# A change to a kernel

A Trainium2 kernel in raw Bass. Each change is traced through the code before it is run; then its result is given, and at the end why.

## The inputs

From the reference program:

~~~python
D_MODEL = 1024
BATCH = 1
SEQ = 256
DEPTH = 1
N_MIXERS = 3
CONF_CONV_WIDTH = 31
POOL_WINDOWS = (2, 4, 8, 16)
POOL_GROUPS = len(POOL_WINDOWS)
POOL_GROUP_DIM = D_MODEL // POOL_GROUPS
SHORT_CONV_WIDTH = 3
FFN_CONV_WIDTH = 3
D_FF = 2816
RMS_EPS = 1e-6
LN_EPS = 1e-5
N_A = (DEPTH + N_MIXERS - 1) // N_MIXERS
N_B = (DEPTH + N_MIXERS - 2) // N_MIXERS
N_C = (DEPTH + N_MIXERS - 3) // N_MIXERS
DEPTH_2 = 2
CHUNK = 64
N_MEM = 256
HEAD_DIM = 64
MIX_WIDTH = (D_MODEL * 3) // 4
N_MIX_HEADS = MIX_WIDTH // HEAD_DIM
MEM_WIDTH = D_MODEL - MIX_WIDTH
N_MEM_HEADS = MEM_WIDTH // HEAD_DIM
DECAY_LORA = 64
AAA_LORA = 64
GATE_LORA = 128
Q_BLOCK = 128
N_MIXERS_2 = 2
N_RWKV = (DEPTH_2 + 1) // 2
N_SB = DEPTH_2 // 2
ALPHA = (2 * DEPTH_2) ** 0.25
BETA = (8 * DEPTH_2) ** -0.25
LNX_EPS = 64e-5
RWKV_SHIFT = 3 * MIX_WIDTH + DECAY_LORA + AAA_LORA + GATE_LORA
RWKV_IN = RWKV_SHIFT + MEM_WIDTH
SB_IN = 3 * MIX_WIDTH + MEM_WIDTH
_drawn_inputs = setup_inputs
def setup_inputs(seed=0):
    out = dict(first_inputs(seed))
    for name, value in second_inputs(seed + 1).items():
        if name != "x":
            out[name + "_2"] = value
    return out
def setup_inputs(seed=0):
    import zlib
    import numpy as np
    out = dict(_drawn_inputs(seed))
    spreads = {}
    factors = {'norm_pre_mix': 3.3,
     'norm_post_mix': 3.123,
     'norm_post_ffn': 3.879,
     'a_pw1_b': 7.69,
     'a_dw_b': 4.049,
     'a_ln_g': 2.985,
     'a_ln_b': 8.0,
     'a_pw2_b': 5.195,
     'f_dw_b': 6.976,
     'rwkv_w_up_2': 8.0,
     'rwkv_k_k_2': 4.919,
     'rwkv_k_a_2': 2.982,
     'rwkv_lnx_g_2': 8.0,
     'rwkv_lnx_b_2': 8.0}
    for name, (base, spread) in spreads.items():
        noise = np.random.default_rng([zlib.crc32(name.encode()), seed]).standard_normal(out[name].shape)
        drawn = base * np.exp(spread * noise) if base else spread * noise
        out[name] = __import__('jax').numpy.asarray(drawn.astype(out[name].dtype))
    for name, factor in factors.items():
        out[name] = (out[name] * factor).astype(out[name].dtype)
    return out
~~~

## The kernel

This version passes the check below. Parts that the changes do not touch are left out, as marked.

~~~python
import math
from contextlib import ExitStack
import concourse.bass as bass
from concourse import mybir
F32 = mybir.dt.float32
F32R = mybir.dt.float32r
ALU = mybir.AluOpType
ACT = mybir.ActivationFunctionType
AX_X = mybir.AxisListType.X
P = 128
SEQ, D, DFF = 256, 1024, 2816
NT = SEQ // P
# ... lines 13 to 18 left out
C = 768
MT6 = C // P
HD = 64
# ... lines 22 to 39 left out
        self.sem, self.total, self.count, self.todo = sem, 0, {}, []
# ... lines 41 to 46 left out
    def up(self, name):
        assert self.todo and self.todo[0] == name, (self.todo[:1], name)
        self.todo.pop(0)
        return self.sem
    def at(self, name):
        return self.count[name]
class Steps:
    def __init__(self, sem):
        self.sem, self.n = sem, 0
# ... lines 56 to 62 left out
class Ring:
# ... lines 64 to 78 left out
    def split_hi(self, act, g):
        act.wait_ge(self.loaded[g % 2], self.load_no[g])
        if g >= 2:
            act.wait_ge(self.used, g - 1)
        act.activation(self.parts[:, g % 2, 0], self.raw[:, g % 2], ACT.Copy).then_inc(self.hi_done, 1)
# ... lines 84 to 94 left out
    pe.matmul(out, lhs[0], rhs[0], start=start, stop=False)
    pe.matmul(out, lhs[0], rhs[1], start=False, stop=False)
    return pe.matmul(out, lhs[1], rhs[0], start=False, stop=stop)
# ... lines 98 to 109 left out
    first, at = {}, 0
# ... lines 111 to 116 left out
    def up(name, w, cols):
        first[name] = len(ring_a)
        v = w.rearrange("(k p) n -> p k n", p=P)
        for ranges in cols:
            at, dmas = 0, []
            for a, b in ranges:
                dmas.append(((at, at + KD * (b - a)), ("p (k n) -> p k n", {"k": KD}), v[:, :, a:b]))
                at += KD * (b - a)
            ring_a.append(dmas)
# ... lines 126 to 153 left out
def build_program(nc, A, out):
    with ExitStack() as ctx:
# ... lines 156 to 182 left out
        ps = ctx.enter_context(nc.psum_tensor("ps", [P, 8, 512], F32))
# ... lines 184 to 222 left out
        pe_out, pe_in = signal("pe_out"), signal("pe_in")
        act_out, dve_out = signal("act_out"), signal("dve_out")
        pool_out = signal("pool_out")
# ... lines 226 to 230 left out
        def rms_root(act, t, src, junk, total, root):
            act_steps.step(act, act.activation(junk, src, ACT.Square, accum_out=stats[:, t, total:total + 1]))
            act.activation(stats[:, t, root:root + 1], stats[:, t, total:total + 1], ACT.Sqrt, bias=eps[:, 0:1],
                           scale=1.0 / D).then_inc(root_done[t], 1)
# ... lines 235 to 281 left out
        def tokens_act(act, i, t, yb, norm):
# ... lines 283 to 288 left out
            act.activation(actT[:, 0, 4:KD, w], src[:, 4:KD], ACT.Copy).then_inc(token_hi[t], 1)
# ... lines 290 to 351 left out
        def whole_act(act):
            for h, ks in enumerate(QUADS):
                act.wait_ge(token_turned[1], h + 1)
                act.activation(actT[:, 0, ks, SECOND], turned_tok[:, 1, ks], ACT.Copy).then_inc(token_hi[1], 1)
# ... lines 356 to 374 left out
        def first_block():
# ... lines 376 to 425 left out
            def mod_take(act, i):
# ... lines 427 to 429 left out
                act.activation(modp[:, i % 2], ps[:, mod_bank(i), 0:MOD_COLS], ACT.Copy).then_inc(mod_taken, 1)
# ... lines 431 to 470 left out
            with nc.Block() as block:
                @block.sync
                def _(sp):
# ... lines 474 to 498 left out
                    sp.dma_start(gate_m[:], A["mod_b"][0, 2 * D:3 * D].partition_broadcast(P)).then_inc(gates_loaded, 16)
                    sp.dma_start(gate_f[:], A["mod_b"][0, 5 * D:6 * D].partition_broadcast(P)).then_inc(gates_loaded, 16)
# ... lines 501 to 558 left out
                def _(act):
# ... lines 560 to 586 left out
                    for j in range(KD):
                        ring_a.split_hi(act, g_pw1 + j + 1)
                        if j == 4:
                            act.wait_ge(mem_loaded, 16)
                            act.activation(mem_parts[:, 0], mem_raw, ACT.Copy).then_inc(mem_hi, 1)
# ... lines 592 to 638 left out
                    for t in range(NT):
# ... lines 640 to 645 left out
                        act.activation(actT[:, 0, 0:4, w], hT[:, 0:4, w], ACT.Copy).then_inc(h_hi[t], 1)
# ... lines 647 to 774 left out
                def _(dve):
# ... lines 776 to 818 left out
                    def normal(q):
# ... lines 820 to 822 left out
                        dve.tensor_tensor(conv[:, pair], conv[:, pair],
                                          rstd.unsqueeze(1).to_broadcast([P, 2, SEQ]), ALU.mult).then_inc(normal_done, 1)
# ... lines 825 to 883 left out
        def ffn_stage(name, conv, norm, hand, next_a, next_b, take):
# ... lines 885 to 944 left out
            def split_a(act, dve, q, j):
                if act is not None:
                    act.wait_ge(ring_a.loaded[q], j * 32 + (la[q] + 32))
                    act.wait_ge(ring_a.used, count(sa, q, j, 2))
                    act.activation(a_parts[:, q, 0], a_raw[:, q], ACT.Copy).then_inc(ring_a.hi_done, 1)
# ... lines 950 to 953 left out
            def split_b(act, lo, q, j):
                if act is not None:
# ... lines 956 to 960 left out
                    act.activation(b_of(q, j)[:, 0], b_raw[:, q], ACT.Copy).then_inc(ring_b.hi_done, 1)
# ... lines 962 to 1000 left out
            def tile_conv(dve, q, j):
# ... lines 1002 to 1004 left out
                for back in (1, 2):
                    for buf, src, half in ((cg, gate, 0), (cu, up, NF)):
                        w = col_at("f_dw_w", (2 - back) * 2 * NF + half + q, j)
                        if back == 2:
                            dve.wait_ge(f_step, j * (2 * per) + (n + (1 if half == 0 else 2)))
# ... lines 1010 to 1101 left out
            def _(act):
# ... lines 1103 to 1142 left out
                if conv:
# ... lines 1144 to 1148 left out
                    def root(t):
                        act.wait_ge(stat_out[t], 1)
                        act.activation(stats[:, t, 9:10], stats[:, t, 8:9], ACT.Sqrt, bias=eps[:, 0:1],
                                       scale=1.0 / D).then_inc(std_out[t], 1)
# ... lines 1153 to 1158 left out
                    act.activation(actT[:, 0, :, FIRST], turned_tok[:, 0], ACT.Copy).then_inc(token_hi[0], 1)
# ... lines 1160 to 1316 left out
        def mem_probsT_act(act, probsT):
            act.wait_ge(mem_pe.sem, mem_pe.at("probsT"))
            act.activation(probsT[:, 0:4], turned[:, 0:4], ACT.Copy).then_inc(mem_act.up("probsT"), 1)
        def mem_hi_act(act):
            act.wait_ge(mem_pe.sem, mem_pe.at("out"))
            act.activation(actT[:, 0, 6:8], ps[:, 6:8, 0:SEQ], ACT.Copy).then_inc(mem_act.up("hi"), 1)
# ... lines 1323 to 1343 left out
        def rwkv_stages(take):
            z, mqT, lora, g_up, SIG, CUM, Av, KK, BON = carve(
                (20, SEQ), (2, SEQ), (C,), (C,), (MT6, SEQ), (MT6, SEQ), (MT6, SEQ), (MT6, SEQ), (MT6, SEQ))
            R, K, V = (z[:, MT6 * i:MT6 * (i + 1)] for i in range(3))
# ... lines 1348 to 1352 left out
            level_mask = [mk[:, l] for l in range(6)]
            pair_mask, below, upto = mk[:, 6], mk[:, 7], mk[:, 8]
# ... lines 1355 to 1383 left out
            def _(sp):
                for g in range(g0 + 2, g0 + 12 + 2):
                    ring_a.load(sp, g)
                    if g == g0 + 2:
                        sp.dma_start(lora[0:HD], A["rwkv_w_up_2"][0]).then_inc(lora_loaded, 16)
                        sp.dma_start(lora[HD:P], A["rwkv_a_up_2"][0]).then_inc(lora_loaded, 16)
# ... lines 1390 to 1482 left out
            def _(act):
                def take_out(c):
                    ring_a.wait_used(act, g0 + c)
                    if c == queries:
                        act.activation(mqT, chunk_bank(c), ACT.Copy, scale=HD ** -0.5)\
                           .then_inc(mem_act.up("queries"), 1)
                    for n, m in enumerate(RWKV_TILES[c]):
                        act.activation(z[:, m], chunk_bank(c)[:, n], ACT.Copy, scale=one_minus_mu[:, m:m + 1])\
                           .then_inc(act_out.up(("z", m)), 1)
                def next_hi(c):
                    ring_a.split_hi(act, g0 + c)
# ... lines 1494 to 1504 left out
                act.activation(low[0:HD], low[0:HD], ACT.Tanh).then_inc(norm_act.up("low"), 1)
# ... lines 1506 to 1518 left out
                for m in range(MT6):
                    ins = act.activation(BON[:, m], K[:, m], ACT.Square, scale=col("k_k", m))
# ... lines 1521 to 1526 left out
                act.activation(wide.rearrange("p t m (h d) -> p (t m h) d", h=2),
                               norm_inv.unsqueeze(2).to_broadcast([P, NT * NH, HD]), ACT.Copy)\
# ... lines 1529 to 1553 left out
            def _(dve):
# ... lines 1555 to 1595 left out
                for m in range(MT6):
                    ins = dve.scalar_tensor_tensor(key[:, m], K[:, m], col("k_k", m), sum_of[m], ALU.mult, ALU.mult)
# ... lines 1598 to 1600 left out
                dve.tensor_tensor(K, K, BON, ALU.mult).then_inc(norm_dve.up("k"), 1)
# ... lines 1602 to 1619 left out
                for m in range(MT6):
                    ins = dve.scalar_tensor_tensor(BON[:, m], R[:, m], col("r_k", m), K[:, m], ALU.mult, ALU.mult)
                ins.then_inc(norm_dve.up("rk"), 1)
                dve.wait_ge(norm_dve.sem, norm_dve.at("rk"))
                dve.tensor_tensor(K, K, Winv, ALU.mult).then_inc(norm_dve.up("kb"), 1)
                dve.wait_ge(norm_act.sem, norm_act.at("W"))
                dve.tensor_tensor(R, R, CUM, ALU.mult).then_inc(norm_dve.up("rw"), 1)
# ... lines 1627 to 1632 left out
            pairs = [mk[:, i, 0:HD] for i in range(10)]
            return (R, K, V, SIG, Av, BON, CUM, KK, lowg, g_up, w_end, pairs[0:6], *pairs[6:10], used)
        def rwkv_core(R, K, V, Q, BB, BON, CUM, KK, lowg, g_up, w_end, level_mask, pair_mask, below, upto, ident2,
                      used, hand, got_norm):
            yb, = carve((NT, D))
# ... lines 1638 to 1646 left out
            H6 = MT6
            Vt, Qt = (CUM.rearrange("p m t -> p (m t)")[:, i * C:(i + 1) * C] for i in range(2))
            Kt, Bt = (KK.rearrange("p m t -> p (m t)")[:, i * C:(i + 1) * C] for i in range(2))
            tok = (Vt, Qt, Kt, Bt)
# ... lines 1651 to 1655 left out
            LkV, S = piece(free, 2, H6, HD), piece(free + C, H6, HD)
            Z, LT, M0, M1, U, SQ = (piece(used + i * C, 2, H6, HD) for i in range(6))
            M = (M0, M1)
            O = piece(used + 6 * C, MT6, 2, HD)
            assert used + 7 * C <= arena_words and C + H6 * HD <= 2 * SEQ + C
            Dm = gate_m[:, 0:C].rearrange("p (a b c) -> p a b c", a=2, b=H6)
            DT = gate_f[:, 0:C].rearrange("p (a b c) -> p a b c", a=2, b=H6)
            A1 = Z
            Oh = O.rearrange("p m a d -> p (m a) d")
            hs = [small[:, 64 + 12 * i:76 + 12 * i] for i in range(4)]
            half = [slice(0, HD), slice(HD, P)]
            twos, sixes = (ps[:, b:b + 2, :].rearrange("p b n -> p (b n)") for b in (0, 6))
            def turned_pair(i):
                b = 2 if i == 3 else 6
# ... lines 1670 to 1675 stand in the diff
                return slice(T * P + c * CHUNK, T * P + (c + 1) * CHUNK)
            def head(mm, p):
                return slice((2 * mm + p) * HD, (2 * mm + p + 1) * HD)
            def first_chunk(T, c):
                return T == 0 and c == 0
            def last_chunk(T, c):
                return T == NT - 1 and c == 1
# ... lines 1683 to 1693 stand in the diff
                    pe_names += both(("Z", l), T) + (both("LkV", T) if l == 1 else [("tr", T, TURN_AT[l])] if l in TURN_AT else [])
                    act_names += both(("Z", l), T) + (both("LkV", T) if l == 1 else [("tok", T, TURN_AT[l])] if l in TURN_AT else [])
# ... lines 1696 to 1702 stand in the diff
                        dve_names += {1: [("cen", 0)], 2: [("var", 0)], 3: [("inv", 0), ("normal", 0)]}.get(l, [])
                pe_names += [e for n in ("A1", "U0", "Lrk", "Lrb") for e in both(n, T)] + [("G", T)]
                act_names += both("A1", T) + both("U0", T) + [("G", T)] + ([("hi", 0)] if T else [])
                dve_names += [("y", 0), ("yg", 0)] if T else []
                dve_names += [(n, T, p) for p in range(2) for n in ("Lrk", "Lrb")] + ([("lo", 0)] if T else [])
                for c in range(2):
                    if not first_chunk(T, c):
                        pe_names += both(("U", c), T) + both(("RS", c), T)
                        act_names += both(("RS", c), T)
                        dve_names += both(("U", c), T)
                    if not last_chunk(T, c):
                        pe_names += [(("S", c), T)]
                        dve_names += ([] if first_chunk(T, c) else [(("S1", c), T)]) + [(("S", c), T)]
                pe_names += both("O", T)
                dve_names += both("O", T)
            pe_names += [("nt", 1)]
            act_names += [("sq", 1), ("std", 1), ("ln", 1, 0), ("ln", 1, 1), ("hi", 1, 0), ("hi", 1, 1)]
            dve_names += [(n, 1) for n in ("sum", "mean", "cen", "var", "inv", "normal")]
            dve_names += [(n, 1, g) for g in range(2) for n in ("y", "yg")] + [("lo", 1, g) for g in range(2)]
            pe_out.events(pe_names)
            act_out.events(act_names)
            dve_out.events(dve_names)
            pool_out.events(pool_names)
            def split_hi(act, c):
                act.wait_ge(ring_a.loaded[(gw + c) % 2], ring_a.load_no[gw + c])
                if c >= 3:
                    act.wait_ge(ring_a.used, gw + c - 2)
                act.activation(parts_of(c, 0), a_raw[:, (gw + c) % 2], ACT.Copy).then_inc(ring_a.hi_done, 1)
# ... lines 1731 to 1735 left out
            def _(sp):
                for g in range(gw + 2, gw + 5):
                    ring_a.load(sp, g)
                sp.wait_ge(dve_out.sem, dve_out.at(("Lrb", 1, 1)))
                sp.wait_ge(pool_out.sem, pool_out.at((("M", 5), 1, 1)))
# ... lines 1741 to 1744 left out
            def _(pe):
# ... lines 1746 to 1748 left out
                    for m in range(MT6):
                        ins = pe.transpose(two[:, m * P:(m + 1) * P], O[:, m], ident[:])
                    ins.then_inc(pe_out.up(("nt", T)), 1)
                def tokens_turned(T, i):
                    two = turned_pair(i)
# ... lines 1754 to 1782 stand in the diff
                    for l in LV:
# ... lines 1784 to 1797 stand in the diff
                            if l < 5:
                                pe.wait_ge(act_out.sem, act_out.at(("LkV", T, 1) if l == 2 else ("tok", T, 1)))
                            tokens_turned(T, TURN_AT[l])
                        if T and l == 4:
                            pe.wait_ge(act_out.sem, act_out.at(("tok", T, 2)))
                            norm_turn(0)
                        for p in range(2):
# ... lines 1805 to 1828 stand in the diff
                                        start=True, stop=True)
# ... lines 1830 to 1837 stand in the diff
                                              Vt[half[c], head(mm, p)], start=mm == 0, stop=False,
                                              skip_group_check=True)
                    for p in range(2):
                        for mm in range(H6):
                            for c in range(2):
                                pe.matmul(bank(3 + 2 * p)[half[c], mm], M0[half[c], p, mm], Vt[half[c], head(mm, p)],
                                          start=mm == 0, stop=False, skip_group_check=True)
                    for c in range(2):
                        if not first_chunk(T, c):
                            pe.wait_ge(act_out.sem, act_out.at(("U0", T, 1)))
                            pe.wait_ge(dve_out.sem, dve_out.at((("S", 0), T) if c else (("S", 1), T - 1)))
                            for mm in range(H6):
                                for p in range(2):
                                    ins = pe.matmul(bank(6 + p)[half[c], mm], A1[half[p], c, mm], S[half[p], mm, :],
                                                    start=True, stop=True)
                                    if mm == H6 - 1:
                                        ins.then_inc(pe_out.up((("U", c), T, p)), 1)
                            pe.wait_ge(act_out.sem, act_out.at((("RS", 0), T, 1) if c and T else ("G", T)))
                            for mm in range(H6):
                                for p in range(2):
                                    ins = pe.matmul(bank(p)[half[c], mm], R[half[p], mm, chunk(T, c)],
                                                    S[half[p], mm, :], start=True, stop=True)
                                    if mm == H6 - 1:
                                        ins.then_inc(pe_out.up((("RS", c), T, p)), 1)
                        if not last_chunk(T, c):
                            if first_chunk(T, c):
                                pe.wait_ge(act_out.sem, act_out.at(("U0", T, 1)))
                            else:
                                pe.wait_ge(dve_out.sem, dve_out.at((("U", c), T, 1)))
                            for mm in range(H6):
                                for p in range(2):
                                    ins = pe.matmul(bank(2 + 2 * c)[half[p], mm], Bt[half[c], head(mm, p)],
                                                    U[half[c], p, mm], start=False, stop=True,
                                                    skip_group_check=True)
                            ins.then_inc(pe_out.up((("S", c), T)), 1)
                    pe.wait_ge(dve_out.sem, dve_out.at((("U", 1), T, 1)))
                    for p in range(2):
                        for mm in range(H6):
                            for c in range(2):
                                ins = pe.matmul(bank(3 + 2 * p)[half[c], mm], M1[half[c], p, mm], U[half[c], p, mm],
# ... lines 1878 to 1902 left out
                down(2, BLOCKS[3:]).then_inc(ring_a.used, 1)
                turn_tokens(pe, hand, 0)
                down(3, BLOCKS[3:]).then_inc(ring_a.used, 1)
                keep_busy(pe, 14)
            @block.scalar
# ... lines 1908 to 1914 stand in the diff
                                   ACT.Square).then_inc(act_out.up(("sq", T)), 1)
                def std(T):
                    act.wait_ge(dve_out.sem, dve_out.at(("var", T)))
                    act.activation(hs[2], hs[1], ACT.Sqrt, bias=eps[:, 2:3], scale=1.0 / HD)\
                        .then_inc(act_out.up(("std", T)), 1)
# ... lines 1920 to 1927 left out
                for T in range(NT):
                    for p in range(2):
                        act.wait_ge(pe_out.sem, pe_out.at(("LbT", T, p)))
                        if T:
                            act.wait_ge(pool_out.sem, pool_out.at((("M", 5), 0, p)))
                        act.activation(LT[:, p], bank(p), ACT.Copy).then_inc(act_out.up(("LT", T, p)), 1)
                    token_side(T, 0)
                    for l in LV:
                        for p in range(2):
                            act.wait_ge(pe_out.sem, pe_out.at((("Z", l), T, p)))
                            act.activation(Z[:, p], bank(p), ACT.Copy).then_inc(act_out.up((("Z", l), T, p)), 1)
                        if l == 1:
                            for p in range(2):
                                act.wait_ge(pe_out.sem, pe_out.at(("LkV", T, p)))
                                act.activation(LkV[:, p], bank(6 + p), ACT.Copy)\
# ... lines 1943 to 1950 stand in the diff
                            std(0)
                        elif T and l == 4:
                            affine_out(0, range(TRI))
                        elif T and l == 5:
                            affine_out(0, range(TRI, MT6), ("ln", 0))
                    for c in range(2):
                        act.wait_ge(pe_out.sem, pe_out.at(("A1", T, c)))
                        act.activation(A1[:, c], bank(c), ACT.Copy).then_inc(act_out.up(("A1", T, c)), 1)
                    for p in range(2):
                        act.wait_ge(pe_out.sem, pe_out.at(("U0", T, p)))
                        act.activation(U[:, p], bank(6 + p), ACT.Copy).then_inc(act_out.up(("U0", T, p)), 1)
                    act.wait_ge(pe_out.sem, pe_out.at(("G", T)))
                    act.activation(K[:, :, half_of[T]], twos[:, 0:C].rearrange("p (m t) -> p m t", m=MT6), ACT.Copy)\
                        .then_inc(act_out.up(("G", T)), 1)
                    if T:
                        act.wait_ge(dve_out.sem, dve_out.at(("yg", 0)))
# ... lines 1967 to 1973 stand in the diff
                                act.wait_ge(pe_out.sem, pe_out.at((("RS", c), T, p)))
                                if T == 0:
# ... lines 1976 to 1981 stand in the diff
                    affine_out(1, range(TRI * g, TRI * g + TRI), ("ln", 1, g))
                for g in range(2):
                    ms = slice(TRI * g, TRI * g + TRI)
                    act.wait_ge(dve_out.sem, dve_out.at(("yg", 1, g)))
                    act.activation(actT[:, 0, ms, half_of[1]], V[:, ms, half_of[1]], ACT.Copy)\
                        .then_inc(act_out.up(("hi", 1, g)), 1)
                split_hi(act, 3)
                split_hi(act, 4)
                norm_act_side(act, hand, yb, 1.0, norm)
            @block.gpsimd
            def _(pool):
                for T in range(NT):
                    for p in range(2):
# ... lines 1995 to 2003 stand in the diff
                        for p in range(2):
                            if l > 2:
                                pool.wait_ge(pe_out.sem, pe_out.at((("Z", l - 2), T, p)))
                            pool.tensor_tensor(M[l % 2][:, p], LT[:, p], bmask(level_mask[l]),
                                               ALU.mult).then_inc(pool_out.up((("M", l), T, p)), 1)
            @block.vector
            def _(dve):
                wide = lambda s: s.unsqueeze(2).to_broadcast([P, NH, HD])
                def norm_sum(T):
# ... lines 2013 to 2015 left out
                    dve.tensor_scalar(hs[0], hs[0], 1.0 / HD, None, ALU.mult).then_inc(dve_out.up(("mean", T)), 1)
# ... lines 2017 to 2028 left out
                def gated(ms, T, ln, gate, y, yg):
# ... lines 2030 to 2034 left out
                    dve.tensor_tensor(v, v, K[:, ms, half_of[T]], ALU.mult).then_inc(dve_out.up(yg), 1)
# ... lines 2036 to 2045 left out
                dve.memset(O[0:CHUNK], 0.0).then_inc(dve_out.up("zero"), 1)
                for T in range(NT):
                    for p in range(2):
                        dve.wait_ge(pe_out.sem, pe_out.at(("Lb", T, p)))
                        dve.tensor_tensor(Dm[:, p], bank(2 + p), bmask(pair_mask), ALU.mult)\
                            .then_inc(dve_out.up(("D1", T, p)), 1)
# ... lines 2052 to 2079 stand in the diff
                        elif T and l == 2:
                            norm_var(0)
                        elif T and l == 3:
                            norm_scale(0)
                    if T:
                        gated(slice(0, MT6), 0, ("ln", 0), ("G", 0), ("y", 0), ("yg", 0))
                    for p in range(2):
                        for name, b, dst in (("Lrk", 2, M0), ("Lrb", 4, M1)):
                            dve.wait_ge(pe_out.sem, pe_out.at((name, T, p)))
                            dve.tensor_tensor(dst[:, p], bank(b + p), bmask(upto), ALU.mult)\
# ... lines 2090 to 2093 left out
                    for c in range(2):
                        rc = half[c]
                        if not first_chunk(T, c):
                            dve.wait_ge(act_out.sem, act_out.at(("U0", T, 1)))
                            for p in range(2):
                                dve.wait_ge(pe_out.sem, pe_out.at((("U", c), T, p)))
                                dve.tensor_tensor(U[rc, p], U[rc, p], bank(6 + p)[rc], ALU.add)\
                                    .then_inc(dve_out.up((("U", c), T, p)), 1)
                        if not last_chunk(T, c):
                            dve.wait_ge(pe_out.sem, pe_out.at((("S", c), T)))
                            w = w_end[:, :, 2 * T + c:2 * T + c + 1].to_broadcast([P, H6, HD])
                            if first_chunk(T, c):
                                ins = dve.tensor_tensor(S, bank(2), w, ALU.mult)
                            else:
                                dve.tensor_tensor(S, S, bank(2 + 2 * c), ALU.add)\
# ... lines 2109 to 2113 left out
                    for p in range(2):
                        dve.wait_ge(pe_out.sem, pe_out.at(("O", T, p)))
                        dve.tensor_tensor(O[:, :, p], O[:, :, p], bank(3 + 2 * p), ALU.add)\
# ... lines 2117 to 2136 left out
        def stick_stages(take, hand, got_norm):
            W = SEQ + P
            QT, KT, Vt, mqT, sg, kp, later, attT, probs, probsT, mix = carve(
                (MT6, SEQ), (MT6, SEQ), (NT, C), (2, SEQ), (2, 2, W), (2, 2, W), (2, 2, W), (2, 2, W),
                (2 * NMH, NMEM), (2 * NMH, SEQ), (6, SEQ))
            yb, = carve((NT, D))
# ... lines 2143 to 2149 left out
            bank = lambda c: (c - 1) % 2 if c else 4
# ... lines 2151 to 2162 left out
            pool_out.events([("sg", m) for m in range(MT6)])
# ... lines 2164 to 2173 left out
            def _(pool):
# ... lines 2175 to 2182 left out
                for m in range(MT6):
                    pool.wait_ge(act_out.sem, act_out.at(("sig", m)))
                    diag = sg[:, m % 2, :, P:W]
                    for p in range(2):
                        d = diag[:, p].rearrange("p (a s) -> p a s", a=2)
                        ins = pool.tensor_tensor(d, d, before.unsqueeze(1).to_broadcast([P, 2, P]), ALU.mult)
                    ins.then_inc(pool_out.up(("sg", m)), 1)
            @block.tensor
            def _(pe):
                def project(c, n):
                    g = g0 + c
                    for k in range(KD):
                        if c == 0 and n == 0:
                            wait_tokens(pe, k, got)
                        out_ = ps[:, bank(c), n * SEQ:(n + 1) * SEQ]
# ... lines 2198 to 2206 left out
                def scores(m):
# ... lines 2208 to 2210 left out
                    for p in range(2):
                        r = slice(p * HD, p * HD + HD)
# ... lines 2213 to 2226 left out
                def mixed(m):
                    pe.wait_ge(act_out.sem, act_out.at(("attT", m)))
                    pe.wait_ge(act_out.sem, act_out.at(("in", v_at[m // 2])))
                    for p in range(2):
                        r, h = slice(p * HD, p * HD + HD), 2 * m + p
                        v = [Vt[:, t, h * HD:(h + 1) * HD] for t in range(NT)]
# ... lines 2233 to 2308 left out
            def _(act):
# ... lines 2310 to 2331 left out
                def mix_hi(k, src):
                    act.activation(actT[:, 0, k:k + 2], src, ACT.Copy).then_inc(act_out.up(("hi", k)), 1)
# ... lines 2334 to 2337 left out
                def split_hi(c):
                    act.wait_ge(ring_a.loaded[(gw + c) % 2], ring_a.load_no[gw + c])
                    if c > 2:
                        act.wait_ge(ring_a.used, gw + (2 if c == 3 else 1))
                    act.activation(parts_of(c, 0), a_raw[:, (gw + c) % 2], ACT.Copy).then_inc(ring_a.hi_done, 1)
                take[0](act)
                for c in range(1, 11):
# ... lines 2345 to 2347 left out
                    elif c == 5:
# ... lines 2349 to 2351 left out
                        act.activation(mix[:, 4:6], ps[:, 6:8, 0:SEQ], ACT.Copy).then_inc(mem_act.up("hi"), 1)
# ... lines 2353 to 2388 left out
            def _(dve):
                def attention(m):
# ... lines 2391 to 2408 left out
                    dve.wait_ge(pool_out.sem, pool_out.at(("sg", m)))
# ... lines 2410 to 2499 left out
~~~

## The check

Each version is built for the chip and then run in the instruction-level simulator with its race detector on. The run must end, and the outputs must be finite and agree with the reference within bounds. A version can fail by a data race, a semaphore race, a deadlock, NaN or inf, wrong values, a read of memory that it has not written, or a refusal by the build. The simulator fills memory that was never written with NaN and refuses most reads of bytes that still belong to an earlier tile.

## Change 1, to the kernel above

~~~diff
--- before.py
+++ after.py
@@ -1670,6 +1670,8 @@
                 return ps[:, b:b + 2, :].rearrange("p b n -> p (b n)")
             def bank(b):
                 return ps[:, b, 0:H6 * HD].rearrange("p (m t) -> p m t", m=H6)
+            def margins(p):
+                return ps[:, 3 * p:3 * p + 3, H6 * HD:512].rearrange("p a (b t) -> p a b t", b=2)
             def bmask(m):
                 return m.unsqueeze(1).to_broadcast([P, H6, HD])
             def chunk(T, c):
@@ -1683,11 +1685,11 @@
             pe_names, act_names, dve_names, pool_names = [], [], ["zero"], []
             both = lambda name, T: [(name, T, 0), (name, T, 1)]
             for T in range(NT):
-                pe_names += [e for n in ("LbT", "Lb", "LkT") for e in both(n, T)] + [("tr", T, 0)]
+                pe_names += [e for n in ("LbT", "Lb", "LbTs", "LkT") for e in both(n, T)] + [("tr", T, 0)]
                 act_names += both("LT", T) + [("tok", T, 0)]
-                dve_names += [(n, T, p) for p in range(2) for n in ("D1", ("D", 0))]
-                dve_names += both("LkT", T) + [("DT1", T, 1), (("DT", 0), T, 1)]
-                pool_names += both(("M", 1), T) + [("DT1", T, 0), (("DT", 0), T, 0)]
+                dve_names += [(n, T, p) for p in range(2) for n in ("D1", ("D", 0), "DT1")]
+                dve_names += [(("DT", 0), T, 1)] + both("LkT", T)
+                pool_names += both(("M", 1), T) + [(("DT", 0), T, 0)]
                 if T:
                     dve_names += [("sum", 0), ("mean", 0)]
                 for l in LV:
@@ -1696,7 +1698,7 @@
                     if T and l == 4:
                         pe_names += [("nt", 0)]
                     pe_names += [(n, T, p) for p in range(2) for n in ((("dD", l), ("dDT", l)) if l < 5 else (("dDT", l),))]
-                    dve_names += [(n, T, p) for p in range(2) for n in ((("D", l), ("DT", l)) if l < 5 else (("DT", l),))]
+                    dve_names += (both(("D", l), T) if l < 5 else []) + both(("DT", l), T)
                     pool_names += both(("M", l), T) if l > 1 else []
                     if T:
                         act_names += {2: [("sq", 0)], 3: [("std", 0)], 5: [("ln", 0)]}.get(l, [])
@@ -1754,29 +1756,45 @@
                     for m in range(MT6):
                         ins = pe.transpose(two[:, m * P:(m + 1) * P], (V, Q, K, BB)[i][:, m, half_of[T]], ident[:])
                     ins.then_inc(pe_out.up(("tr", T, i)), 1)
-                def products(T, name, b, lhs, rhs):
+                def products(T, name, out, lhs, rhs, crossed=False):
                     for mm in range(H6):
                         for p in range(2):
                             for c in range(2):
-                                ins = pe.matmul(bank(b + p)[half[c], mm], lhs[half[p], mm, chunk(T, c)],
+                                ins = pe.matmul(out(p, mm)[half[1 - c if crossed else c]], lhs[half[p], mm, chunk(T, c)],
                                                 rhs[half[p], mm, chunk(T, c)], start=True, stop=True)
                             if mm == H6 - 1:
                                 ins.then_inc(pe_out.up((name, T, p)), 1)
-                def squares(p, b, lhs, rhs):
+                def in_banks(b):
+                    return lambda p, mm: bank(b + p)[:, mm]
+                def in_margins(p, mm):
+                    return margins(p)[:, mm // 2, mm % 2]
+                def across(p, b, lhs, rhs, away):
                     for mm in range(H6):
                         for c in range(2):
-                            ins = pe.matmul(bank(b)[half[c], mm], lhs[half[c], p, mm], rhs[half[c], p, mm],
+                            frm = half[1 - c if away else c]
+                            ins = pe.matmul(bank(b)[half[c if away else 1 - c], mm], lhs[frm, p, mm], rhs[frm, p, mm],
                                             start=True, stop=True)
                     return ins
+                def increments(p, T, l):
+                    for mm in range(H6):
+                        for c in range(2):
+                            at = half[1 - c]
+                            d = pe.matmul(bank(2 + p)[half[c], mm], DT[at, p, mm], Z[at, p, mm],
+                                          start=True, stop=True) if l < 5 else None
+                            dt = pe.matmul(bank(4 + p)[at, mm], Z[at, p, mm], DT[at, p, mm], start=True, stop=True)
+                    if l < 5:
+                        d.then_inc(pe_out.up((("dD", l), T, p)), 1)
+                    dt.then_inc(pe_out.up((("dDT", l), T, p)), 1)
                 for T in range(NT):
                     if T:
                         pe.wait_ge(act_out.sem, act_out.at((("RS", 1), 0, 1)))
-                    products(T, "LbT", 0, BB, Q)
+                    products(T, "LbT", in_banks(0), BB, Q)
                     if T:
                         pe.wait_ge(dve_out.sem, dve_out.at((("S", 1), 0)))
                         pe.wait_ge(dve_out.sem, dve_out.at(("O", 0, 1)))
-                    products(T, "Lb", 2, Q, BB)
-                    products(T, "LkT", 4, K, Q)
+                    products(T, "Lb", in_banks(2), Q, BB)
+                    products(T, "LbTs", in_banks(4), BB, Q, crossed=True)
+                    products(T, "LkT", in_margins, K, Q)
                     if T == 0:
                         pe.wait_ge(mem_dve.sem, mem_dve.at("lo"))
                     tokens_turned(T, 0)
@@ -1784,14 +1802,14 @@
                         for p in range(2):
                             pe.wait_ge(pool_out.sem, pool_out.at((("M", l), T, p)))
                             pe.wait_ge(dve_out.sem, dve_out.at((("D", l - 1), T, p)))
-                            squares(p, p, M[l % 2], Dm).then_inc(pe_out.up((("Z", l), T, p)), 1)
+                            across(p, p, M[l % 2], Dm, False).then_inc(pe_out.up((("Z", l), T, p)), 1)
                         if l == 1:
                             pe.wait_ge(act_out.sem, act_out.at(("tok", T, 0)))
                             for p in range(2):
                                 pe.wait_ge(dve_out.sem, dve_out.at(("LkT", T, p)))
                                 for mm in range(H6):
                                     for c in range(2):
-                                        ins = pe.matmul(bank(6 + p)[half[c], mm], U[half[c], p, mm],
+                                        ins = pe.matmul(bank(6 + p)[half[1 - c], mm], U[half[c], p, mm],
                                                         Vt[half[c], head(mm, p)], start=True, stop=True)
                                 ins.then_inc(pe_out.up(("LkV", T, p)), 1)
                         elif l in TURN_AT:
@@ -1805,24 +1823,24 @@
                             pe.wait_ge(act_out.sem, act_out.at((("Z", l), T, p)))
                             made = dve_out if l > 1 or p else pool_out
                             pe.wait_ge(made.sem, made.at((("DT", l - 1), T, p)))
-                            if l < 5:
-                                squares(p, 2 + p, DT, Z).then_inc(pe_out.up((("dD", l), T, p)), 1)
-                            squares(p, 4 + p, Z, DT).then_inc(pe_out.up((("dDT", l), T, p)), 1)
+                            increments(p, T, l)
                     for p in range(2):
                         pe.wait_ge(dve_out.sem, dve_out.at((("DT", 5), T, p)))
-                    for c in range(2):
-                        for mm in range(H6):
+                    for mm in range(H6):
+                        for c in range(2):
+                            at = half[1 - c]
                             for p in range(2):
-                                ins = pe.matmul(bank(c)[half[p], mm], Qt[half[c], head(mm, p)], DT[half[c], p, mm],
+                                ins = pe.matmul(bank(c)[half[p], mm], Qt[at, head(mm, p)], DT[at, p, mm],
                                                 start=True, stop=True)
-                        ins.then_inc(pe_out.up(("A1", T, c)), 1)
+                            if mm == H6 - 1:
+                                ins.then_inc(pe_out.up(("A1", T, c)), 1)
                     pe.wait_ge(act_out.sem, act_out.at(("tok", T, 3)))
                     if T:
                         pe.wait_ge(act_out.sem, act_out.at(("ln", 0)))
                     for p in range(2):
-                        squares(p, 6 + p, DT, LkV).then_inc(pe_out.up(("U0", T, p)), 1)
-                    products(T, "Lrk", 2, K, R)
-                    products(T, "Lrb", 4, BB, R)
+                        across(p, 6 + p, DT, LkV, True).then_inc(pe_out.up(("U0", T, p)), 1)
+                    products(T, "Lrk", in_banks(2), K, R)
+                    products(T, "Lrb", in_banks(4), BB, R)
                     pe.wait_ge(act_out.sem, act_out.at(("A1", T, 1)))
                     for m in range(MT6):
                         ins = pe.matmul(twos[:, m * P:(m + 1) * P], g_up[:, m * P:(m + 1) * P], lowg[:, half_of[T]],
@@ -1830,8 +1848,8 @@
                     ins.then_inc(pe_out.up(("G", T)), 1)
                     for p in range(2):
                         pe.wait_ge(dve_out.sem, dve_out.at(("Lrb", T, p)))
-                    for c in range(2):
-                        for mm in range(H6):
+                    for mm in range(H6):
+                        for c in range(2):
                             for p in range(2):
                                 if not last_chunk(T, c):
                                     pe.matmul(bank(2 + 2 * c)[half[p], mm], Kt[half[c], head(mm, p)],
@@ -1908,7 +1926,12 @@
             def _(act):
                 def token_side(T, i):
                     act.wait_ge(pe_out.sem, pe_out.at(("tr", T, i)))
-                    act.activation(tok[i], turned_pair(i)[:, 0:C], ACT.Copy).then_inc(act_out.up(("tok", T, i)), 1)
+                    if i == 1:
+                        act.activation(Qt[half[1]], turned_pair(i)[half[0], 0:C], ACT.Copy)
+                        ins = act.activation(Qt[half[0]], turned_pair(i)[half[1], 0:C], ACT.Copy)
+                    else:
+                        ins = act.activation(tok[i], turned_pair(i)[:, 0:C], ACT.Copy)
+                    ins.then_inc(act_out.up(("tok", T, i)), 1)
                 def square(T):
                     act.wait_ge(dve_out.sem, dve_out.at(("cen", T)))
                     act.activation(SQ.rearrange("p a b c -> p (a b c)"), O.rearrange("p m a d -> p (m a d)"),
@@ -1943,8 +1966,8 @@
                                     .then_inc(act_out.up(("LkV", T, p)), 1)
                         elif l in TURN_AT:
                             token_side(T, TURN_AT[l])
-                        if T == 0 and l in (1, 4):
-                            split_hi(act, l // 4)
+                        if T == 0 and l == 4:
+                            split_hi(act, 0)
                         if T and l == 2:
                             square(0)
                         elif T and l == 3:
@@ -1967,7 +1990,7 @@
                         act.activation(actT[:, 0, 0:MT6, half_of[0]], V[:, :, half_of[0]], ACT.Copy)\
                             .then_inc(act_out.up(("hi", 0)), 1)
                     else:
-                        split_hi(act, 2)
+                        split_hi(act, 1)
                     for c in range(2):
                         if not first_chunk(T, c):
                             for p in range(2):
@@ -1976,6 +1999,8 @@
                                     act.wait_ge(dve_out.sem, dve_out.at("zero"))
                                 act.activation(O[half[c], :, p], bank(p)[half[c]], ACT.Copy)\
                                     .then_inc(act_out.up((("RS", c), T, p)), 1)
+                    if T == 0:
+                        split_hi(act, 2)
                 square(1)
                 std(1)
                 for g in range(2):
@@ -1995,9 +2020,7 @@
                         pool.wait_ge(act_out.sem, act_out.at(("LT", T, p)))
                         pool.tensor_tensor(M[1][:, p], LT[:, p], bmask(level_mask[1]),
                                            ALU.mult).then_inc(pool_out.up((("M", 1), T, p)), 1)
-                    pool.tensor_tensor(DT[:, 0], LT[:, 0], bmask(level_mask[0]), ALU.mult)\
-                        .then_inc(pool_out.up(("DT1", T, 0)), 1)
-                    pool.wait_ge(pool_out.sem, pool_out.at(("DT1", T, 0)))
+                    pool.wait_ge(dve_out.sem, dve_out.at(("DT1", T, 0)))
                     pool.tensor_tensor(DT[:, 0], DT[:, 0], bmask(ident2), ALU.add)\
                         .then_inc(pool_out.up((("DT", 0), T, 0)), 1)
                     for l in LV[1:]:
@@ -2052,28 +2075,30 @@
                         dve.wait_ge(dve_out.sem, dve_out.at(("D1", T, p)))
                         dve.tensor_tensor(Dm[:, p], Dm[:, p], bmask(ident2), ALU.add)\
                             .then_inc(dve_out.up((("D", 0), T, p)), 1)
-                    for p in range(2):
-                        dve.wait_ge(pe_out.sem, pe_out.at(("LkT", T, p)))
-                        dve.tensor_tensor(U[:, p], bank(4 + p), bmask(below), ALU.mult)\
-                            .then_inc(dve_out.up(("LkT", T, p)), 1)
-                    dve.wait_ge(act_out.sem, act_out.at(("LT", T, 1)))
-                    dve.tensor_tensor(DT[:, 1], LT[:, 1], bmask(level_mask[0]), ALU.mult)\
-                        .then_inc(dve_out.up(("DT1", T, 1)), 1)
+                        dve.wait_ge(pe_out.sem, pe_out.at(("LbTs", T, p)))
+                        dve.tensor_tensor(DT[:, p], bank(4 + p), bmask(level_mask[0]), ALU.mult)\
+                            .then_inc(dve_out.up(("DT1", T, p)), 1)
                     dve.wait_ge(dve_out.sem, dve_out.at(("DT1", T, 1)))
                     dve.tensor_tensor(DT[:, 1], DT[:, 1], bmask(ident2), ALU.add)\
                         .then_inc(dve_out.up((("DT", 0), T, 1)), 1)
+                    for p in range(2):
+                        dve.wait_ge(pe_out.sem, pe_out.at(("LkT", T, p)))
+                        dve.tensor_tensor(U[:, p].rearrange("p (a b) t -> p a b t", b=2), margins(p),
+                                          below.unsqueeze(1).unsqueeze(1).to_broadcast([P, 3, 2, HD]), ALU.mult)\
+                            .then_inc(dve_out.up(("LkT", T, p)), 1)
                     if T:
                         norm_sum(0)
                     for l in LV:
-                        for p in range(2):
-                            if l < 5:
+                        if l < 5:
+                            for p in range(2):
                                 dve.wait_ge(pe_out.sem, pe_out.at((("dD", l), T, p)))
                                 dve.tensor_tensor(Dm[:, p], Dm[:, p], bank(2 + p), ALU.add)\
                                     .then_inc(dve_out.up((("D", l), T, p)), 1)
+                        for p in range(2):
                             dve.wait_ge(pe_out.sem, pe_out.at((("dDT", l), T, p)))
                             dve.tensor_tensor(DT[:, p], DT[:, p], bank(4 + p), ALU.add)\
                                 .then_inc(dve_out.up((("DT", l), T, p)), 1)
-                        if T == 0 and l == 2:
+                        if T == 0 and l == 5:
                             split_lo(dve, 0)
                         elif T and l == 1:
                             norm_centre(0)
~~~

### Trace

1. The diff, in order.
- New `margins(p)`: columns 384:512 of PSUM banks 3p..3p+2, so banks 0-2 for p=0 and 3-5 for p=1.
- Event lists: `LbTs` added for PE; `DT1` moves wholly to DVE; D and DT events regrouped.
- PE: `products` takes an output function; `LbTs` goes crossed to banks 4,5; `LkT` goes to the margins; `across` and `increments` replace `squares`; the LkV output is crossed; A1 and the Kt loop are reordered.
- ACT: `Qt` is written with its halves swapped; `split_hi` calls move.
- Pool: waits for DVE's `DT1`, then adds the identity.
- DVE: `DT` comes from bank(4+p); `LkT` is read from the margins; D loop before DT loop; `split_lo(dve, 0)` moves to l=5.

2. Event order. PE at the start of T issues LbT, Lb, LbTs, LkT for p=0,1, then tr 0, which matches the list. DVE does D1, D0, DT1 for p=0, the same for p=1, then (DT,0) for p=1, then LkT twice; the list reads `for n in ("D1", ("D", 0), "DT1")`, then `(("DT", 0), T, 1)`, then `both("LkT", T)`. Pool does M1 twice, then (DT,0,p=0). `increments(p, T, l)` raises dD, then dDT, for each p; the list has the same. DVE in the level loop has D for both p and then DT for both p, also equal. A1 rises at mm=5, c=0 and then c=1. The `up` asserts hold.

3. Do the crossed halves agree? LbTs of chunk c lands in half[1-c], so DT is crossed. Z comes from `across(..., False)`: source half[c], output half[1-c], crossed. In `increments`, at = half[1-c]: d reads DT[at] and Z[at] and writes half[c], so Dm stays uncrossed; dt stays in at. LkV writes half[1-c]. U0 with away=True reads half[1-c] and writes half[c], uncrossed. A1 reads `Qt[at]`; `Qt[half[1]]` is filled from turned half[0]. The algebra closes, given masks that repeat over the two halves; their content is left out.

4. Column coverage. `in_margins(p, mm)` gives bank 3p + mm//2, columns 384 + 64(mm%2). mm=0: bank 0, 384:448. mm=3: bank 1, 448:512. mm=5: bank 2, 448:512. For p=1 the banks are 3,3,4,4,5,5. DVE reads the same six blocks into `U[:, p]` split as (a b). No bytes overlap `bank(b)`, which ends at 384. Shapes [P,3,2,64] agree with `below` broadcast.

5. Do different PE row tiles meet in one bank and quadrant? In `products` the row tile is half[p]. Margins for p=0 and p=1 are in disjoint banks. LbTs ends in bank 4 from row tile 0, and the first LkT write of row tile 1 into bank 4 is at mm=2, several matmuls later. In `across`, the quadrants of c=0 and c=1 differ. In `increments`, row tile 1-c writes half[c] of bank 2+p and half[1-c] of bank 4+p; no two row tiles share a quadrant of a bank there. A1 uses bank c with source half[1-c] only. These close.

6. Do two engines meet in one bank during LkT? The Trainium skill's PSUM page says two engines on one bank × quadrant collide even at disjoint columns, reads included, and that guarding must be by bank × quadrant, not by address. PE issues LbTs and then `products(T, "LkT", in_margins, K, Q)` with no wait between. ACT does `act.wait_ge(pe_out.sem, pe_out.at(("LbT", T, p)))` and then reads `bank(p)`, banks 0 and 1 on all partitions. PE's LkT for p=0 writes banks 0 and 1 at mm=0..3. Nothing makes PE wait for `("LT", T, p)`. That pair is unordered.

7. The same for DVE. DVE waits for `("Lb", T, 0)` and reads bank 2; PE writes bank 2's margin at mm=4,5 of LkT. DVE waits for `("LbTs", T, 0)` and reads bank 4 through `dve.tensor_tensor(DT[:, p], bank(4 + p), ...)`. That increment comes on LbTs mm=5, p=0; after the p=1 pair PE starts LkT, whose mm=2,3, p=1 writes hit bank 4 and mm=4,5 hit bank 5. DVE's read covers 384 columns and is preceded by its D work, so it lies naturally over those writes. PE's waits on DVE before LkT at T=1, `("S", 1), 0` and `("O", 0, 1)`, concern T=0 readers and order none of this.

8. A later pair. DVE's LkT read of `margins(0)` touches banks 0,1,2. PE's Z at l=1 writes banks 0 and 1 after only M1 and `("D", 0)`; DVE issues D0 before the LkT reads, so Z may run during them. PE waits for `("LkT", T, p)` only before LkV, after Z. ACT also reads banks 0 and 1 for Z, unordered with DVE's margins read. So bank sharing is open here too. `increments` comes after the LkT wait and closes.

9. How the old order kept banks apart: LkT went to banks 4,5, read by DVE after its own increment, with nothing else in those banks; S uses banks 2,4 and O banks 3,5. In the printed part of this core, sharing of a bank by different engines without order begins with the margins.

10. Remaining places. DT is overwritten by DVE at T=1 after LbTs(1), issued after PE's last T=0 reads of DT. U is rewritten at T=1 after `("O", 0, 1)`, which covers its T=0 readers. Pool's new wait is on an increment before any DVE wait for Pool, so no cycle shows. `twos` for G covers bank 0's margin, but LkT data there was consumed before LkV. Qt's two ACT writes carry one increment, on the second; ACT is a strict FIFO. Each moves 64 partitions between starts 0 and 64. The `split_hi` order stays 0,1,2,3,4; the later `split_lo` calls are left out, so whether one of them waits ahead of `split_hi(act, 2)` cannot be settled.

11. Weighing. Values and event counts hold on the printed lines. The fault met first is PE's LkT write into the margins of banks that ACT and DVE are reading, with no wait either way, from T=0 on. The byte ranges are disjoint, so detection rests on the check treating a bank as the unit, which the chip does. The forecast is a PSUM bank conflict, with a pass left open should only bytes be compared.

Verdict before the run: it fails with a data race (chance of passing: 39 in 100).

### Result

The version failed with a data race.

~~~text
PsumBankConflict: PSUM bank conflict (core 0): PE WRITE(ps) and the earlier Activation READ(ps) both use PSUM bank 0, partitions 0-31, and nothing orders them: the earlier instruction is Activation instruction #415 and engine PE is only synchronized with Activation instructions through #413.
Prior Instruction I-6851 : ACT Activation wait:S[pe_out]>=1 out=[dt.float32@arena_set+15616:[[20306, 128], [1, 384]]] in=[dt.float32@ps_set:[[4096, 128], [1, 384]], 0, 1, 0] func=ActivationFunctionType.Copy  update:S[act_out]++1
Current Instruction I-5249 :  PE Matmult out=[dt.float32@ps_set+384:[[4096, 64], [1, 64]]] in=[dt.float32@arena_set+7168:[[20306, 64], [1, 64]], dt.float32@arena_set+1536:[[20306, 64], [1, 64]]] start_tensor_calc=True stop_tensor_calc=True tile_size=(64, 64) tile_position=(0, 0) 
~~~

## Trying a fix

Step 6 found it: I-5249 is PE's first `LkT` write, `ps`+384 in bank 0; I-6851 is ACT's `LT` read there. The repair must order that write after `LT` and step 7's DVE reads, and `Z` at l=1 after step 8's margins read.

~~~diff
--- before.py
+++ after.py
@@ -1795,4 +1795,6 @@
                     products(T, "Lb", in_banks(2), Q, BB)
                     products(T, "LbTs", in_banks(4), BB, Q, crossed=True)
+                    pe.wait_ge(act_out.sem, act_out.at(("LT", T, 1)))
+                    pe.wait_ge(dve_out.sem, dve_out.at(("DT1", T, 1)))
                     products(T, "LkT", in_margins, K, Q)
                     if T == 0:
@@ -1802,5 +1804,5 @@
                         for p in range(2):
                             pe.wait_ge(pool_out.sem, pool_out.at((("M", l), T, p)))
-                            pe.wait_ge(dve_out.sem, dve_out.at((("D", l - 1), T, p)))
+                            pe.wait_ge(dve_out.sem, dve_out.at((("D", l - 1), T, p) if l > 1 else ("LkT", T, 0)))
                             across(p, p, M[l % 2], Dm, False).then_inc(pe_out.up((("Z", l), T, p)), 1)
                         if l == 1:
~~~

`("LT", T, 1)` frees banks 0 and 1; `("DT1", T, 1)`, after both `D1` reads, frees banks 2 to 5. For l=1, `("LkT", T, 0)` follows both `("D", 0)` events and the read of `margins(0)`. Neither ACT nor DVE needs `LkT` data before the awaited events, so no cycle appears, and no count changes. The risk is a hidden fault, likely in left-out `split_lo` calls beside the moved `split_hi`, or in masks across crossed halves. Chance of passing: 77 in 100.

The patched version passed the check.

The run confirms the cause of step 6 and shows that the new waits close no cycle. It tested both hunks together, so the wait before `Z` is not proven alone; the patched version was not run on a chip. The patch cures the fault and keeps the margins. It gives up the overlap of `LkT` with the `LT`, `D1` and `DT1` reads, and of the first `Z` with DVE's read of `margins(0)`.

## Why change 1 failed

The Trainium skill's PSUM page gives the rule: order engines by bank × quadrant, not by address. Before the change `LkT` had banks 4 and 5, whose reader there waited for `LkT` itself.

A chip can be harmed: the page measures PE writes against ScalarE reads at disjoint columns as colliding, with wrong read data and status 1004. Whether these accesses overlap in time was not measured.

The trace in hindsight. The forecast before the run was right. Step 6 decided it. The result settles the doubt left in step 11: between different engines in PSUM the checker goes by bank and partitions, as its message names them, not by bytes. The DVE pairs of step 7 and the Z pairs of step 8 are not named by the message and were not run alone; the patched version orders them by waits while `LkT` stays in the margins.

Step 7's claim that the read "lies naturally over those writes" is a timing guess. Step 5 closes row tiles too easily for bank 4: "several matmuls later" is a distance, not a wait. The patched version's wait for `("DT1", T, 1)` orders that pair as well. Step 5 also misses bank 1, which `LbT` for p=1 writes from row tile 1 and `LkT` for p=0 writes from row tile 0 at mm=2 and 3, with only queue order between them; the wait for `("LT", T, 1)` orders that pair. For `across` it compares only c=0 with c=1: the first `Z` writes half[0] of banks 0 and 1 from row tile 1 after `LkT` wrote there from row tile 0, and the wait for `("LkT", T, 0)` now stands between them. Step 7 leaves out bank 3, where DVE's `D1` read for p=1 meets the `LkT` writes for p=1 at mm=0 and 1; the wait for `("DT1", T, 1)` covers it. Step 3 rested on mask contents left out, and step 10 left the `split_lo` order open; the patched version keeps both and passes in the simulator.

To carry over. When a change puts a matmul result into unused columns of PSUM banks, list every other engine's access to those banks and look for a wait that orders each one by bank × quadrant; do the same for PE's own writes there from another row tile. Disjoint columns within one bank and quadrant protect neither two different engines from each other nor PE writes from different row tiles of one tiling mode.
